# A change to a kernel

A Trainium2 kernel in raw Bass. Each change is traced through the code before it is run; then its result is given, and at the end why.

## The inputs

From the reference program:

~~~python
D_MODEL = 1024
BATCH = 1
SEQ = 1024
DEPTH = 2
DEC_BATCH = 8
DEC_SEQ = 16
PAST_LEN = 128
CHUNK = 64
N_MIXERS = 2
N_A = (DEPTH + 1) // 2
N_B = DEPTH // 2
H_A = 4
DK = D_MODEL // (2 * H_A)
DV = D_MODEL // H_A
QK_W = H_A * DK
V_W = H_A * DV
A_PROJ = 2 * QK_W + 2 * V_W + 2 * H_A
GATE_CAP = 15.0
F_BIAS = 3.0
MLP_CHUNK = 128
G_B = 4
MLP_INNER = 2 * D_MODEL
DG = MLP_INNER // G_B
D_FF = -(-8 * D_MODEL // (3 * 256)) * 256
EPS = 1e-6
kernel_name = 'hybrid_mlstm_chunkmlp_stream_step'
_drawn_inputs = setup_inputs
def setup_inputs(seed: int = 0) -> dict:
    key = jax.random.key(seed)
    ks = jax.random.split(key, 24)
    f32 = jnp.float32
    nrm = lambda k, s, sc: jax.random.normal(k, s, f32) * sc
    a_b_gate = jnp.concatenate([
        nrm(ks[8], (N_A, H_A), 0.1),
        F_BIAS + nrm(ks[9], (N_A, H_A), 0.5)], axis=-1)
    return {
        'x_prompt': nrm(ks[0], (BATCH, SEQ, D_MODEL), 1.0),
        'x_sample': nrm(ks[1], (DEC_BATCH, DEC_SEQ, D_MODEL), 1.0),
        'state_C': nrm(ks[2], (DEC_BATCH, N_A, H_A, DV, DK), 0.1),
        'state_n': nrm(ks[3], (DEC_BATCH, N_A, H_A, DK), 0.5),
        'state_m': nrm(ks[4], (DEC_BATCH, N_A, H_A), 0.5),
        'g_mix': 1.0 + nrm(ks[5], (DEPTH, D_MODEL), 0.02),
        'g_ffn': 1.0 + nrm(ks[6], (DEPTH, D_MODEL), 0.02),
        'g_final': 1.0 + nrm(ks[7], (D_MODEL,), 0.02),
        'a_w_in': nrm(ks[10], (N_A, D_MODEL, A_PROJ), D_MODEL ** -0.5),
        'a_b_gate': a_b_gate,
        'a_g_out': 1.0 + nrm(ks[11], (N_A, V_W), 0.02),
        'a_w_out': nrm(ks[12], (N_A, V_W, D_MODEL), V_W ** -0.5),
        'b_w_in': nrm(ks[13], (N_B, D_MODEL, 2 * MLP_INNER), D_MODEL ** -0.5),
        'b_g_v': 1.0 + nrm(ks[14], (N_B, MLP_INNER), 0.02),
        'b_w_s': nrm(ks[15], (N_B, G_B, MLP_CHUNK, MLP_CHUNK), MLP_CHUNK ** -0.5),
        'b_b_s': 1.0 + nrm(ks[16], (N_B, G_B, MLP_CHUNK), 0.02),
        'b_w_out': nrm(ks[17], (N_B, MLP_INNER, D_MODEL), MLP_INNER ** -0.5),
        'f_w_gu': nrm(ks[18], (DEPTH, D_MODEL, 2 * D_FF), D_MODEL ** -0.5),
        'f_w_down': nrm(ks[19], (DEPTH, D_FF, D_MODEL), D_FF ** -0.5),
    }
def setup_inputs(seed=0):
    import zlib
    import numpy as np
    out = dict(_drawn_inputs(seed))
    spreads = {}
    factors = {'g_ffn': 2.974, 'g_final': 2.865, 'a_g_out': 4.658, 'b_g_v': 2.786, 'b_b_s': 5.418}
    for name, (base, spread) in spreads.items():
        noise = np.random.default_rng([zlib.crc32(name.encode()), seed]).standard_normal(out[name].shape)
        drawn = base * np.exp(spread * noise) if base else spread * noise
        out[name] = __import__('jax').numpy.asarray(drawn.astype(out[name].dtype))
    for name, factor in factors.items():
        out[name] = (out[name] * factor).astype(out[name].dtype)
    return out
~~~

## The kernel

This version passes the check below. Parts that the changes do not touch are left out, as marked.

~~~python
from contextlib import ExitStack
import concourse.bass as bass
import concourse.mybir as mybir
from concourse.alu_op_type import AluOpType as ALU
ACT = mybir.ActivationFunctionType
F32 = mybir.dt.float32
F32R = mybir.dt.float32r
P = 128
D = 1024
KD = D // P
SEQ = 1024
DEC_B, DEC_S = 8, 16
NT = (SEQ + DEC_B * DEC_S) // P
NP = SEQ // P
TOK = NT * P
NG = 3
TG = TOK // NG
TPG = NT // NG
H, DK, DV = 4, 128, 256
QK_W, V_W = H * DK, H * DV
A_PROJ = 2 * QK_W + 2 * V_W + 2 * H
CAP = 15.0
INNER = 2 * D
NF = INNER // P
G_B = 4
FPG = NF // G_B
D_FF = 2816
# ... lines 28 to 31 left out
FREE_UNITS = 5
G_OUT, G_MIX, G_FFN, G_FINAL, G_V, G_ALL = 0, KD, 3 * KD, 5 * KD, 6 * KD, 6 * KD + NF
Q_A, Q_M, Q_WI, Q_EMT, Q_WS, Q_DECAY, NQ = 0, 1, 2, 3, 4, 5, 6
class WeightPhase:
# ... lines 36 to 40 left out
    def count(self, i, u, add=0):
        return i * self.n + (self.base + u + add)
# ... lines 43 to 46 left out
N_FFN = D_FF // (2 * P)
# ... lines 48 to 53 left out
W_BU = WeightPhase(W_BV, NF // 4, [1, 0, 2, 0], [3, 2, 3, 2])
W_BO = WeightPhase(W_BU, KD // 2, [1, 2, 0, 2], [3, 2, 3, 2])
V_ROUNDS = [range(0, 5), range(5, NT)]
V_BANK = [0, 1, 2, 3, 4, 5, 6, 7, 4]
VW = 2 * P
# ... lines 59 to 73 left out
N_DOWN = KD * NG
N_POS0, N_POS = 12, 18
POS_LAYER = N_POS0 + N_POS * (N_FFN - 1)
# ... lines 77 to 85 left out
def product(layer, i, kind, s):
    return step(i, 4, 4 * (N_FFN - 1) * layer - 4 + 2 * kind + s + 1)
def summed_left(layer, i, kind, n):
    return step(i, 8, 8 * (N_FFN - 1) * layer - 8 + 4 * kind + n)
def final_sum(layer, i, kind, s, n):
    return step(i, 12, 12 * (N_FFN - 1) * layer - 12 + 6 * kind + 3 * s + n + 1)
def loaded_raw(layer, i, which):
    return step(i, 48, 16 * (3 * N_FFN * layer + which + 1))
# ... lines 94 to 100 stand in the diff
def u_pieces(i):
    return (U_PIECES_LAST, U_FREES_LAST) if type(i) is int and i == NF // 4 - 1 else (U_PIECES, U_FREES)
def splits_after(n):
    done = sum(v for k, v in SPLITS_AFTER.items() if k < n)
    return P_ORDER[done:done + SPLITS_AFTER.get(n, 0)]
LAST_K = KD - 1
PLAIN_NORMS = [0, 2]
def hi_done(n, g, k):
    return KD * NG * PLAIN_NORMS.index(n) + BY_GROUP.index((g, k)) + 1
def lo_done(n, g, k):
    return hi_done(n, g, k)
LATE = 2 * TPG
LATE_SUMS = {12: (0, 0), 13: (0, 1), 14: (0, 2)}
LN_DVE = [NP, 0, 2, 4, 6]
LN_ACT = [1, 3, 5, 7]
TICKETS = (["s"] * 3 + ["ctr"] * 4 + ["nt"] + ["u"] * NP + ["us"] * 4 + ["un", "cfin"]
# ... lines 117 to 126 left out
def build(nc, x_prompt, x_sample, state_C, state_n, state_m, g_mix, g_ffn, g_final,
# ... lines 128 to 131 left out
    with ctx:
        def sb(name, shape, dt=F32, stack=ctx):
            return stack.enter_context(nc.sbuf_tensor(name, shape, dt))
        def sem(name):
            return ctx.enter_context(nc.semaphore(name))
# ... lines 137 to 140 left out
        ident = sb("ident", [P, P])
        ones = sb("ones", [P, P])
        gains = sb("gains", [P, G_ALL])
        r_tok = gains[:, 0:NT]
        tri = sb("tri", [P, P])
        tri_s = sb("tri_s", [P, P])
        eps_t = sb("eps_t", [P, 1])
# ... lines 148 to 157 left out
        with ExitStack() as part:
# ... lines 159 to 162 left out
            rstd_f = sb("rstd_f", [P, TOK], F32, part)
# ... lines 164 to 182 left out
        with ExitStack() as part:
# ... lines 184 to 187 left out
            v_tok = pa("v_tok", [P, NT, DV + 1])
            sig_o = pa("sig_o", [P, 2, TOK])
            dmat = pa("dmat", [P, NT, P])
# ... lines 191 to 232 left out
        with ExitStack() as part:
            vs = sb("vs", [P, NT, NF, P], F32, part)
        with ExitStack() as part:
# ... lines 236 to 248 left out
            with ExitStack() as sub:
                rstd_b = sb("rstd_b", [P, TOK], F32, sub)
# ... lines 251 to 258 left out
        ps = [ctx.enter_context(nc.psum_tensor(f"ps{b}", [P, 512], F32)) for b in range(8)]
        def bank(b, n=TG):
            return ps[b % 8][:, 0:n]
# ... lines 262 to 269 left out
        hi_split, split, used = sem("hi_split"), sem("units_split"), sem("units_used")
# ... lines 271 to 273 left out
        x_diff, x_t1, x_sums = sem("x_diff"), sem("x_t1"), sem("x_sums")
        first_mm = sem("first_mm")
        prod_mm = [sem(f"prod_mm{x}") for x in range(7)]
        p1_kept, p6_added, p5_added = sem("p1_kept"), sem("p6_added"), sem("p5_added")
        p7_added, u_added = sem("p7_added"), sem("u_added")
# ... lines 279 to 284 stand in the diff
        act_step = sem("act_step")
        pool_step = sem("pool_step")
        gt_mm, gt_act, gt_scaled, gt_tr, gate_pe, gate_dve, gate_act = (
            sem(x) for x in ("gt_mm", "gt_act", "gt_scaled", "gt_tr", "gate_pe", "gate_dve", "gate_act"))
        a_mm, a_evac, a_sig, v_mm = sem("a_mm"), sem("a_evac"), sem("a_sig"), sem("v_mm")
# ... lines 290 to 307 left out
        d_add = [sem(f"d_add{x}") for x in range(2)]
# ... lines 309 to 319 left out
        ps_hi, ps_lo = sem("ps_hi"), sem("ps_lo")
# ... lines 321 to 323 left out
        def tok(t, g):
            return t[..., g * TG:(g + 1) * TG]
# ... lines 326 to 343 left out
        def _(sp):
# ... lines 345 to 375 left out
            def head(h):
# ... lines 377 to 382 left out
                for u in (2, 3):
                    sp.wait_ge(split, W_HEADS.count(h, u, -1))
# ... lines 385 to 397 left out
                sp.dma_start(m_row, row_kept[bass.ds(h, 1), Q_M, :].to_broadcast([P, TOK])).then_inc(m_back, 16)
                sp.dma_start(qw[:, :], row_kept[bass.ds(h, 1), Q_WI, :].to_broadcast([P, TOK])).then_inc(wi_back, 16)
# ... lines 400 to 424 left out
            def ffn(layer, before):
# ... lines 426 to 442 left out
                with sp.Fori(0, N_FFN - 1) as i:
# ... lines 444 to 455 left out
            ffn(0, W_HEADS)
            sp.wait_ge(left_lo, POS_LAYER)
            b_in = b_w_in[0].rearrange("(k p) n -> p k n", p=P)
            for u in range(2 * V_GROUPS):
                sp.wait_ge(split, W_BV.count(0, u, -1))
# ... lines 461 to 467 stand in the diff
            load_u(0, 0)
            load_u(0, 1)
            sp.wait_ge(ln_stat, 1)
            sp.dma_start(w_s_in[:, :, :], b_w_s[0].rearrange("g t s -> t g s")).then_inc(b_loaded, 16)
            sp.wait_ge(bv_mm, NT * V_GROUPS)
# ... lines 473 to 478 left out
            def load_gain(q):
                if q >= 2:
                    sp.wait_ge(row_stored[q % 2], 16)
                sp.dma_start(row_buf[q % 2], b_g_v[0:1, q * RQ:(q + 1) * RQ].to_broadcast([P, RQ]))\
# ... lines 483 to 497 left out
            sp.dma_start(rstd_b[:, :], rstd_kept.to_broadcast([P, TOK])).then_inc(b_rstd_back, 16)
# ... lines 499 to 514 left out
        def _(pool):
# ... lines 516 to 557 left out
            def split_unit(phase, i, u, slot_free=None):
                r, s = phase.raw(u), phase.slots[u]
                if slot_free is None:
                    pool.wait_ge(used, phase.count(i, u, 1 + FREE_UNITS - phase.back[u]))
                else:
                    pool.wait_ge(*slot_free)
                pool.wait_ge(raw_loaded[r], phase.loads(i, u) * 16)
                nc.gpsimd.tensor_tensor(w_hi[s][:, :, :], w_raw[r][:, :, :],
                                        ones[:, :].unsqueeze(1).to_broadcast([P, KD, P]), ALU.mult)\
                    .then_inc(hi_split, 1)
                pool.wait_ge(hi_split, phase.count(i, u, 1))
                nc.gpsimd.tensor_tensor(w_lo[s][:, :, :], w_raw[r][:, :, :], w_hi[s][:, :, :].bitcast(F32),
                                        ALU.subtract).then_inc(split, 1)
# ... lines 571 to 581 left out
            def ffn(layer):
                def lower(i, pos, src):
                    pool.wait_ge(left_hi, prepared(layer, i, pos))
                    nc.gpsimd.tensor_tensor(left(layer, w_lo, pos), src, left(layer, w_hi, pos).bitcast(F32),
                                            ALU.subtract).then_inc(left_lo, 1)
# ... lines 587 to 590 left out
                with pool.Fori(0, N_FFN - 1) as i:
# ... lines 592 to 619 left out
                    for pos in range(4):
                        lower(i, 14 + pos, raw_half(pos % 2, pos // 2))
            ffn(0)
            split_unit(W_BV, 0, 0, (prod_mm[P4], 4 * (N_FFN - 1)))
            split_unit(W_BV, 0, 1, (d_mm[0], N_DOWN * (N_FFN - 1) + 2 * KD + KH))
            split_unit(W_BV, 0, 2, (d_mm[0], N_DOWN * N_FFN))
            for u in range(3, 2 * V_GROUPS):
                split_unit(W_BV, 0, u)
# ... lines 628 to 634 stand in the diff
        @block.tensor
        def _(pe):
            for _ in range(FREE_UNITS - 1):
                pe.drain().then_inc(used, 1)
            def passes(out, slot, blocks, hi, lo, first, last_one, frees=False, ready=None):
                n, total = 0, 3 * len(blocks)
                for k in blocks:
                    if ready is not None:
                        ready(k)
                    for w, x in ((w_hi, hi), (w_hi, lo), (w_lo, hi)):
                        ins = pe.matmul(out, w[slot][:, k, :], x(k), start=(first and n == 0),
                                        stop=(last_one and n == total - 1))
                        if n == 0 and frees:
                            ins.then_inc(used, 1)
                        n += 1
                return ins
            def unit_piece(phase, u, g, b, norm=None, frees=None):
                def ready(k):
                    pe.wait_ge(n_lo, lo_done(norm, g, k))
# ... lines 654 to 666 stand in the diff
                for k in range(KD):
                    pe.wait_ge(n_lo, lo_done(0, g, k))
                    for m, (w, x) in enumerate(((w_hi, xn_hi), (w_hi, xn_lo), (w_lo, xn_hi))):
                        ins = pe.matmul(bank(GATE_BANKS[g])[0:2 * H, :], w[W_GATES.slots[0]][:, k, 0:2 * H],
                                        tok(x[:, k, :], g), start=(k == 0 and m == 0), stop=(k == KD - 1 and m == 2))
                        if g == 0 and k == 0 and m == 0:
                            ins.then_inc(used, 1)
                ins.then_inc(gt_mm, 1)
            pe.wait_ge(const_ok, 1)
            for c in range(NT):
                if c == TPG:
                    pe.wait_ge(rows_loaded, 16 * 5)
                    pe.transpose(ps[6][:, 0:G_ALL], gain_rows[:, :], ident[0:G_ALL, 0:G_ALL])\
                        .then_inc(gains_turned, 1)
                if c % TPG == 0:
                    pe.wait_ge(x_loaded[c // TPG], 16 * TPG)
                if c == TPG:
                    pe.wait_ge(gains_ready, 1)
                for half in range(2):
# ... lines 686 to 688 left out
                    for k in range(4):
                        ins = pe.transpose(ps[t % 8][:, k * P:(k + 1) * P],
                                           x_in[:, c, (4 * half + k) * P:(4 * half + k + 1) * P], ident[:, :])
# ... lines 692 to 752 left out
            def head(h):
# ... lines 754 to 762 left out
                def v_half(c, half, begins):
                    u, b = 2 + half, HEAD_V_BANK[c]
                    if half == 0:
                        if c < 6:
                            pe.wait_ge(a_evac, h * 6 + (c + 1))
                        else:
                            pe.wait_ge(a_vtok, h * NT + (c - 5))
                    for k in range(KH):
                        kk = KH * half + k
                        for m, (x, w) in enumerate(((xn_hi, w_hi), (xn_lo, w_hi), (xn_hi, w_lo))):
                            ins = pe.matmul(bank(b, DV), x[:, kk, c * P:(c + 1) * P],
                                            wide(w[W_HEADS.slots[u]])[:, k, :], start=(kk == 0 and m == 0),
                                            stop=(kk == KD - 1 and m == 2))
                            if begins and k == 0 and m == 0:
                                ins.then_inc(used, 1)
                    if half == 1:
                        ins.then_inc(v_mm, 1)
                for u in range(2):
                    pe.wait_ge(split, W_HEADS.count(h, u, 1))
# ... lines 782 to 788 left out
                for rnd, tiles_ in enumerate(V_ROUNDS):
                    for half in range(2):
                        if rnd == 0:
                            pe.wait_ge(split, W_HEADS.count(h, 2 + half, 1))
# ... lines 793 to 806 left out
                pe.wait_ge(split, W_HEADS.count(h, 4, 1))
# ... lines 808 to 810 left out
                def wait_bank(t):
# ... lines 812 to 816 left out
                    elif t < HEAD_O_BANK:
                        pe.wait_ge(a_vtok, h * NT + NP - 2 + t + 1)
# ... lines 819 to 841 left out
                pe.transpose(ps[t % 8][:, 0:DEC_B], n_nat[:, :], ident[0:DEC_B, 0:DEC_B]).then_inc(t_pe, 1)
                for c in range(NP):
                    t = ticket("u", c)
                    wait_bank(t)
                    pe.matmul(bank(t, DV + 1), k_tok[:, c, :], v_tok[:, c, :], start=True, stop=True)\
                        .then_inc(t_pe, 1)
                pe.wait_ge(a_kb, h + 1)
                for j in range(2):
                    for half in range(2):
                        t = ticket("us", 2 * j + half)
                        wait_bank(t)
                        pe.matmul(ps[t % 8][:, :], v_tok[:, NP, j * P:(j + 1) * P],
# ... lines 854 to 856 left out
                pe.matmul(ps[t % 8][0:DEC_B, 0:DK], b_mem[:, :], k_tok[:, NP, :], start=True, stop=True)\
# ... lines 858 to 860 left out
                pe.wait_ge(t_dve, h * N_DVE + taken(ticket("u", NP - 1)))
                for j in range(2):
                    ins = pe.transpose(ps[t % 8][:, j * P:(j + 1) * P], state[:, NP, j * P:(j + 1) * P], ident[:, :])
                ins.then_inc(t_pe, 1)
                for c in range(NT):
                    t = ticket("pv", c)
# ... lines 867 to 877 stand in the diff
                    ins.then_inc(t_pe, 1)
                pe.wait_ge(split, W_HEADS.count(h, 5, 1))
                def o_piece(g):
                    t = ticket("o", g)
                    wait_bank(t)
                    unit_piece(W_HEADS, 5, g, t).then_inc(t_pe, 1)
                def output_turn(g):
                    pe.wait_ge(a_fac, h * 3 + (g + 2))
                    for j in range(2):
                        t = ticket("ht", 2 * g + j)
                        wait_bank(t)
                        for c in range(TPG):
                            ins = pe.transpose(bank(t)[:, c * P:(c + 1) * P],
                                               num[:, g * TPG + c, j * P:(j + 1) * P], ident[:, :])
# ... lines 892 to 898 left out
                pe.wait_ge(split, W_HEADS.count(h, 7, 1))
# ... lines 900 to 915 left out
            def ffn(layer, n, bank_free):
# ... lines 917 to 936 left out
                def sum_first(g):
                    pe.wait_ge(summed, NG * (n - 1) + g + 1)
                    pe.matmul(bank(7 - g), ones[:, :], tok(rstd_f[:, :], g), start=True, stop=True).then_inc(r_sum, 1)
                def down(i, first):
                    for g in range(NG):
# ... lines 942 to 945 left out
                        for j in range(KD):
# ... lines 947 to 950 left out
                            if m >= 8:
                                pe.wait_ge(da, step(i, N_DOWN, m + 1))
# ... lines 953 to 963 left out
                for at, (c, q) in enumerate(FIRST_GATE):
# ... lines 965 to 972 left out
                    if b > 4:
                        pe.wait_ge(r_root, NG * (n - 1) + 8 - b)
# ... lines 975 to 980 left out
                with pe.Fori(0, N_FFN - 1) as i:
                    for kind in range(2):
                        for j, s in STEPS:
# ... lines 984 to 988 left out
                            elif j == P3:
                                pe.wait_ge(p5_added, product(layer, i, kind, s))
                            elif j == P4:
                                pe.wait_ge(p7_added, product(layer, i, kind, s))
                            elif kind == 0:
                                pe.wait_ge(da, step(i, N_DOWN, 4 * s + o + 1))
# ... lines 995 to 1000 left out
            def v_half(group, tiles_, h):
                u = 2 * group + h
                pe.wait_ge(split, W_BV.count(0, u, 1))
                for c in tiles_:
                    if h == 0:
                        b = V_BANK[c]
                        if c == NT - 1:
                            pe.wait_ge(bv_gelu, NT * group + V_BANK.index(b) + 1)
                        elif group == 0:
                            pe.wait_ge(d_add[0], N_DOWN * N_FFN + b + 1)
                        else:
# ... lines 1012 to 1019 stand in the diff
                            pe.wait_ge(n_lo, lo_done(2, c // TPG, kk))
                        for m, (x, w) in enumerate(((xn_hi, w_hi), (xn_lo, w_hi), (xn_hi, w_lo))):
                            ins = pe.matmul(bank(V_BANK[c], VW), x[:, kk, c * P:(c + 1) * P],
                                            wide(w[W_BV.slots[u]])[:, k, :], start=(kk == 0 and m == 0),
                                            stop=(kk == KD - 1 and m == 2))
                            if c == tiles_[0] and k == 0 and m == 0 and tiles_ is V_ROUNDS[h]:
                                ins.then_inc(used, 1)
                    if h == 1:
                        ins.then_inc(bv_mm, 1)
            for group in range(V_GROUPS):
# ... lines 1030 to 1042 stand in the diff
            def u_piece(i, n):
                order, frees = u_pieces(i)
                u, g = order[n]
                if g == 0:
                    pe.wait_ge(split, W_BU.count(i, u, 1))
                pe.wait_ge(bu_gate, i * 12 + (n + 1))
                unit_piece(W_BU, u, g, n % 6, None, n in frees).then_inc(bu_mm, 1)
            for n in range(6):
                pe.wait_ge(bv_gelu, NT * (V_GROUPS - 1) + max(t for t in range(NT) if V_BANK[t] == n) + 1)
                u_piece(0, n)
                if n == 3:
# ... lines 1054 to 1056 left out
                    for a, src in enumerate((w_s_in, w_s_smp)):
                        for g in range(G_B):
                            ins = pe.transpose(ps[6 + a][:, g * P:(g + 1) * P], src[:, g, :], ident[:, :])
                        ins.then_inc(bw_tr, 1)
            for c in range(NT):
# ... lines 1062 to 1065 left out
                pe.wait_ge(mix_ok, 1 if c < NP else 2)
# ... lines 1067 to 1084 left out
            with pe.Fori(0, KD // 2) as i:
                for u in range(4):
                    j, a = u // 2, u % 2
                    pe.wait_ge(split, W_BO.count(i, u, 1))
                    for g in range(NG):
                        def ready(k):
                            pe.wait_ge(ps_lo, P_ORDER.index((g, KD * a + k)) + 1)
# ... lines 1092 to 1100 left out
            def late_rows(tiles_, b):
                for c in tiles_:
                    if c < TPG:
                        pe.wait_ge(summed, NG * 3 + 1)
# ... lines 1105 to 1108 left out
                    for k in range(KD):
                        if k % KH == 0:
                            pe.wait_ge(squared, NG * 3 + 2 * g + k // KH)
                        ins = pe.matmul(ps[b][:, c:c + 1], sq_late[:, g, k, at:at + P], ones[:, 0:1],
                                        start=(k == 0), stop=(k == KD - 1))
                ins.then_inc(y_sum, 1)
            pe.wait_ge(d_add[1], added + 1)
            late_rows(range(LATE), 0)
            for c in range(NT):
                for half in range(2):
                    t = 2 * c + half
                    if t < 6:
                        pe.wait_ge(d_add[1], added + 2 + t + 1)
                    else:
                        pe.wait_ge(yt_act if half else yt_dve, (t - 6) // 2 + 1)
                    pe.wait_ge(n_full, KD * (c // TPG + 1))
                    for k in range(4):
                        ins = pe.transpose(ps[2 + t % 6][:, k * P:(k + 1) * P],
                                           x_gain[:, 4 * half + k, c * P:(c + 1) * P], ident[:, :])
# ... lines 1128 to 1131 left out
        def _(act):
            def norm(n, gain, added):
                for g, k in BY_GROUP:
                    added(g, k)
                    out, says = (xn_hi, n_hi) if n < 4 else (x_gain, n_full)
                    act.activation(tok(out[:, k, :], g), tok(xT[:, k, :], g), ACT.Copy,
# ... lines 1138 to 1146 stand in the diff
                act.wait_ge(x_loaded[c // TPG], 16 * TPG)
                if c >= 2:
                    act.wait_ge(x_squared, c - 1)
                act.activation(sq_junk[c % 2], x_in[:, c, :], ACT.Square, accum_out=r_v[:, c:c + 1]).then_inc(x_squared, 1)
            for g, ahead, after in ((0, (0, 1), ()), (1, (), (2, 3, 4)), (2, (), (5, 6))):
                for c in ahead:
                    row_squares(c)
                for c in range(g * TPG, (g + 1) * TPG):
                    act.wait_ge(xt_pe, 2 * c + 2)
                    act.activation(xT[:, 4:8, c * P:(c + 1) * P],
                                   ps[(2 * c + 1) % 8][:, :].rearrange("p (k t) -> p k t", k=4), ACT.Copy)\
# ... lines 1158 to 1163 left out
                act.wait_ge(xt_dve, TPG * (g + 1))
                act.wait_ge(xt_act, TPG * (g + 1))
                for k in range(KD):
                    act.activation(tok(xn_hi[:, k, :], g), tok(xT[:, k, :], g), ACT.Copy,
                                   scale=gains[:, G_MIX + k:G_MIX + k + 1]).then_inc(n_hi, 1)
# ... lines 1169 to 1171 left out
            act.activation(r_v[:, :], r_v[:, :], ACT.Sqrt, bias=eps_t[:, :], scale=1.0 / D).then_inc(x_root, 1)
            for g in range(NG):
                act.wait_ge(row_mm, g + 1)
                act.activation(tok(rstd_a[:, :], g), bank(ROW_BANKS[g]), ACT.Copy).then_inc(row_ready, 1)
            for g in range(NG):
                act.wait_ge(gt_rms, g + 1)
                if g == 0:
                    act.wait_ge(small_loaded, 32)
                    act.activation(g_bias[:, :], g_bias[:, :], ACT.Copy, scale=1.0 / CAP).then_inc(act_step, 1)
                    act.wait_ge(act_step, 1)
                act.activation(tok(gT[0:2 * H, :], g), bank(GATE_BANKS[g])[0:2 * H, :], ACT.Tanh, bias=g_bias[:, :],
                               scale=1.0 / CAP).then_inc(gt_act, 1)
            act.wait_ge(gt_scaled, 2)
            act.activation(small[:, 1, :, :], small[:, 1, :, :], ACT.Exp, scale=-1.0).then_inc(act_step, 1)
            act.wait_ge(act_step, 2)
            act.activation(small[:, 1, :, :], small[:, 1, :, :], ACT.Ln, bias=ones[:, 0:1]).then_inc(gate_act, 1)
# ... lines 1188 to 1190 left out
            act.activation(aT[0:2 * NQ * NT, 0:2 * P], ps[7][0:2 * NQ * NT, 0:2 * P], ACT.Copy).then_inc(gate_act, 1)
            act.wait_ge(row_inverse, 1)
            act.drain().then_inc(c_stored, 1)
            with act.Fori(0, H) as h:
# ... lines 1195 to 1201 left out
                for c in range(NT):
                    if c == 0 or c == NP:
                        act.wait_ge(a_dargs, h * 2 + (1 if c < NP else 2))
                    act.activation(dmat[:, c, :], dmat[:, c, :], ACT.Exp, bias=cur[:, Q_A, c:c + 1], scale=-1.0)\
                        .then_inc(a_exp, 1)
                for k in range(4):
                    t = ticket("ctr", k)
                    act.wait_ge(t_pe, h * NTICK + t + 1)
                    act.activation(c_smp[:, 2 * k:2 * k + 2, 0:DV],
                                   ps[t % 8][:, :].rearrange("p (b v) -> p b v", b=2), ACT.Copy).then_inc(t_act, 1)
                t = ticket("nt")
                act.wait_ge(t_pe, h * NTICK + t + 1)
                act.activation(c_smp[:, :, DV], ps[t % 8][:, 0:DEC_B], ACT.Copy).then_inc(t_act, 1)
                t = ticket("cfin")
                act.wait_ge(t_dve, h * N_DVE + taken(ticket("u", NP - 1)))
                act.wait_ge(c_stored, h * 80 + 1)
                act.activation(c_out[:, 2, 0:1], state[:, NP, DV:DV + 1], ACT.Copy).then_inc(act_step, 1)
# ... lines 1219 to 1228 left out
                act.activation(nstat[:, 1, :], nstat[:, 1, :], ACT.Square, scale=EPS ** 0.5).then_inc(den_sq, 1)
                act.wait_ge(a_sqrt, h * 3 + 2)
                act.activation(nstat[:, 3, :], nstat[:, 2, :], ACT.Sqrt).then_inc(a_sqrt, 1)
# ... lines 1232 to 1235 left out
            def ffn(layer, n, gain, added, free):
                def round_left(i, pos, src, *slot_free):
                    act.wait_ge(*slot_free)
                    act.activation(left(layer, w_hi, pos), src, ACT.Copy).then_inc(left_hi, 1)
                def round_first(pos, *slot_free):
                    c, half = (pos // 2 % 2, pos % 2) if pos < 8 else (pos % 2, pos // 2 % 2)
                    act.wait_ge(f_loaded[c], 16 * (3 * N_FFN * layer + pos // 4 + 1))
                    round_left(0, pos, raw_half(c, half), *slot_free)
                def block_hi(q):
                    for k in range(KD):
                        added(LAST_GROUP[q], k)
                        act.activation(xs_hi[:, q // 2, block_of(k // KH, q), k % KH, :], quart(xT[:, k, :], q),
                                       ACT.Copy, scale=gains[:, gain + k:gain + k + 1]).then_inc(x_his, 1)
# ... lines 1249 to 1287 left out
                def keep_p1(i, kind):
                    for s in range(2):
# ... lines 1290 to 1293 left out
                        act.activation(piece_of(hg_hi32, s, 0), bank(4 * s, QT), ACT.Copy).then_inc(p1_kept, 1)
# ... lines 1295 to 1331 left out
                for g in range(NG):
                    act.wait_ge(r_sum, NG * (n - 1) + g + 1)
                    act.activation(tok(rstd_f[:, :], g), bank(7 - g), ACT.Sqrt, bias=eps_t[:, :], scale=1.0 / D)\
                        .then_inc(r_root, 1)
# ... lines 1336 to 1342 left out
                for s in range(2):
                    act.wait_ge(x_diff, 2 * layer + s + 1)
                    for k in range(KH):
                        t1 = xs_lo32[:, s, X_T1, k, :]
                        act.activation(t1, t1, ACT.Copy, scale=gains[:, gain + k:gain + k + 1]).then_inc(x_t1, 1)
# ... lines 1348 to 1367 left out
                with act.Fori(1, N_FFN - 2) as i:
                    body(i, False)
                body(N_FFN - 1, True)
            ffn(0, 1, G_FFN, adds(wd_add, 6 + 24 * (H - 1)),
                [(used, W_HEADS.end + 3), (used, W_HEADS.end + 4), (wd_mm, 24 * H)])
            norm(2, G_MIX + KD, adds(d_add[0], 8 + 24 * (N_FFN - 1)))
            act.wait_ge(y_done, 1)
            def gelu_v(group, at, n):
                act.wait_ge(bv_mm, at * NT + (n + 1) if type(at) is not int else NT * at + n + 1)
                act.activation(vs[:, n, bass.ds(group * 2, 2), :].rearrange("p f t -> p (f t)"), bank(V_BANK[n], VW),
                               ACT.Gelu_apprx_tanh, scale=r_tok[:, n:n + 1]).then_inc(bv_gelu, 1)
            for n in range(NT):
# ... lines 1380 to 1387 stand in the diff
                for n in range(NT):
                    gelu_v(i, i, n)
            act.wait_ge(ln_stat, 1)
            act.activation(rs_v[:, :, 0], mv[:, :, 1], ACT.Sqrt, bias=eps_t[:, :]).then_inc(ln_root, 1)
            act.wait_ge(ln_scale, 1)
            for c in LN_ACT:
                tile = vs[:, c, :, :].rearrange("p f t -> p (f t)")
                act.activation(tile, tile, ACT.Identity, scale=rs_v[:, c, 1:2], bias=rs_v[:, c, 2:3])\
# ... lines 1396 to 1402 left out
            for c in range(NT):
                for q in range(1, 4, 2):
                    t = 4 * c + q
                    act.wait_ge(mx_mm, t + 1)
                    if c == NP:
                        act.wait_ge(gv_done, 4)
                    act.activation(vs[:, c, FPG * q:FPG * (q + 1), :],
                                   ps[6 + t % 2][:, :].rearrange("p (f t) -> p f t", f=FPG), ACT.Copy)\
# ... lines 1411 to 1430 left out
            def finished_group(g, k):
                act.wait_ge(d_add[1], 8 + 24 * (N_FFN - 1) + KD * g + (k + 1 if k < 6 else KD))
            def late_root(b, tiles_):
                act.activation(r_tok[:, tiles_], ps[b][:, tiles_], ACT.Sqrt, bias=eps_t[:, :], scale=1.0 / D)\
                    .then_inc(y_root, 1)
            def late_squares(g, ks):
                act.activation(sq_late[:, g, ks, :], tok(xT[:, ks, :], g), ACT.Square).then_inc(squared, 1)
            for g, k in BY_GROUP:
                finished_group(g, k)
                act.activation(tok(x_gain[:, k, :], g), tok(xT[:, k, :], g), ACT.Copy,
                               scale=gains[:, G_FINAL + k:G_FINAL + k + 1]).then_inc(n_full, 1)
# ... lines 1442 to 1447 left out
            act.wait_ge(y_sum, 2)
            late_root(0, slice(0, LATE))
            late_squares(2, slice(KH, KD))
            act.wait_ge(y_done, 2)
            for c in range(NT):
                if c == LATE:
                    act.wait_ge(y_sum, 3)
                    late_root(1, slice(LATE, NT))
                    act.wait_ge(y_done, 3)
                act.wait_ge(yt_pe, 2 * c + 2)
                act.activation(y_out[:, c, D // 2:D], ps[2 + (2 * c + 1) % 6][:, :], ACT.Copy,
                               scale=r_tok[:, c:c + 1]).then_inc(yt_act, 1)
        @block.vector
        def _(dve):
# ... lines 1462 to 1467 left out
            def add_up(n, g):
# ... lines 1469 to 1473 left out
                dve.tensor_tensor(tok(ss[:, :], g), sq[:, 0, :], sq[:, 1, :], ALU.add).then_inc(summed, 1)
            def add_late(g, part):
# ... lines 1476 to 1481 left out
                else:
                    dve.tensor_tensor(tok(rstd_f[:, :], g), sq[:, 0, :], sq[:, 1, :], ALU.add).then_inc(summed, 1)
            def lower(n, gain, g, k):
                dve.wait_ge(n_hi, hi_done(n, g, k))
                dve.scalar_tensor_tensor(tok(xn_lo[:, k, :], g), tok(xT[:, k, :], g), gains[:, gain + k:gain + k + 1],
                                         tok(xn_hi[:, k, :], g).bitcast(F32), ALU.mult, ALU.subtract).then_inc(n_lo, 1)
            def block_lo(layer, gain, q, k):
                at = (slice(None), q // 2, block_of(k // KH, q), k % KH, slice(None))
                dve.wait_ge(x_his, 40 * layer + KD * q + k + 1)
                dve.scalar_tensor_tensor(xs_lo[at], quart(xT[:, k, :], q), gains[:, gain + k:gain + k + 1],
                                         xs_hi[at].bitcast(F32), ALU.mult, ALU.subtract).then_inc(x_los, 1)
            def turned(g):
# ... lines 1494 to 1501 left out
                dve.wait_ge(xt_dve, TPG * (g + 1))
# ... lines 1503 to 1505 left out
            for _ in range(8):
                dve.drain().then_inc(d_add[0], 1)
                dve.drain().then_inc(d_add[1], 1)
# ... lines 1509 to 1514 left out
            dve.reciprocal(r_v[:, :], r_v[:, :]).then_inc(row_inverse, 1)
            dve.wait_ge(row_inverse, 1)
            dve.tensor_tensor(dmat[:, :, :], ident[:, :].unsqueeze(1).to_broadcast([P, NT, P]),
                              r_v[:, :].unsqueeze(2).to_broadcast([P, NT, P]), ALU.mult).then_inc(row_diag, 1)
            def times_rms(out, b, g):
                return dve.tensor_tensor(out, bank(b), tok(rstd_a[:, :], g), ALU.mult)
            def q_evac(h, g):
                dve.wait_ge(a_mm, h * 9 + g + 1)
                dve.scalar_tensor_tensor(tok(qT[:, :], g), bank(g), float(DK) ** -0.5, tok(rstd_a[:, :], g),
                                         ALU.mult, ALU.mult).then_inc(a_evac, 1)
# ... lines 1525 to 1529 left out
            for g in range(NG):
# ... lines 1531 to 1533 left out
                dve.tensor_tensor(piece, piece, tok(rstd_a[0:2 * H, :], g), ALU.mult).then_inc(gt_rms, 1)
            dve.wait_ge(gt_act, NG)
            dve.tensor_scalar(gT[0:2 * H, :], gT[0:2 * H, :], CAP, None, ALU.mult).then_inc(gt_scaled, 1)
# ... lines 1537 to 1590 left out
            dve.memset(v_tok[:, :, DV:DV + 1], 1.0).then_inc(gate_dve, 1)
# ... lines 1592 to 1595 left out
            def head(h):
# ... lines 1597 to 1626 left out
                dve.tensor_tensor(k_blk, k_tok[:, NP, :].unsqueeze(1).to_broadcast([P, DEC_B, DK]),
                                  b_mem[:, :].unsqueeze(2).to_broadcast([P, DEC_B, DK]), ALU.mult).then_inc(a_kb, 1)
# ... lines 1629 to 1635 left out
                dve.tensor_tensor(dmat[:, NP, :], rows[:, NP, :], tri_s[:, :], ALU.add).then_inc(a_dargs, 1)
                dve.wait_ge(wi_back, h * 16 + 16)
                hlink(dve.tensor_tensor(qw[:, :], qT[:, :], qw[:, :], ALU.mult))
                for g in range(NG):
                    t = ticket("s", g)
                    dve.wait_ge(t_pe, h * NTICK + t + 1)
                    dve.wait_ge(a_exp, h * NT + TPG * (g + 1))
                    part = dmat[:, g * TPG:(g + 1) * TPG, :]
                    dve.tensor_tensor(part, part, tiles(bank(t)), ALU.mult).then_inc(t_dve, 1)
                hlink(dve.memset(state[:, 0, :], 0.0))
                for c in range(NP):
                    t = ticket("u", c)
                    dve.wait_ge(t_pe, h * NTICK + t + 1)
                    dve.scalar_tensor_tensor(state[:, c + 1, :], state[:, c, :], cur[:, Q_DECAY, c:c + 1],
                                             bank(t, DV + 1), ALU.mult, ALU.add).then_inc(t_dve, 1)
# ... lines 1651 to 1663 left out
                dve.scalar_tensor_tensor(n_nat[:, :], n_nat[:, :], nstat[0:DEC_B, 5, 0:1], ps[t % 8][0:DEC_B, 0:DK],
                                         ALU.mult, ALU.add).then_inc(t_dve, 1)
# ... lines 1666 to 1670 left out
                for c in range(NT):
                    t = ticket("pv", c)
                    dve.wait_ge(t_pe, h * NTICK + t + 1)
                    dve.tensor_copy(num[:, c, :], bank(t, DV + 1)).then_inc(t_dve, 1)
# ... lines 1675 to 1682 left out
                dve.scalar_tensor_tensor(t2, ssq, 1.0 / DV, r, ALU.mult, ALU.add).then_inc(a_sqrt, 1)
                dve.wait_ge(a_sqrt, h * 3 + 3)
                hlink(dve.reciprocal(std, std))
                for g in range(NG):
                    part = num[:, g * TPG:(g + 1) * TPG, 0:DV]
                    dve.tensor_tensor(part, part, std.unsqueeze(2)[:, g * TPG:(g + 1) * TPG, :]
                                      .to_broadcast([P, TPG, DV]), ALU.mult).then_inc(a_fac, 1)
# ... lines 1690 to 1702 left out
                for g in range(NG):
                    for j in range(2):
# ... lines 1705 to 1711 left out
                        dve.scalar_tensor_tensor(buf, bank(t), g_h[:, j:j + 1], tok(sig_o[:, j, :], g),
                                                 ALU.mult, ALU.mult).then_inc(t_dve, 1)
# ... lines 1714 to 1724 left out
            with dve.Fori(1, H - 1) as h:
# ... lines 1726 to 1728 left out
            def ffn(layer, n, gain):
# ... lines 1730 to 1734 left out
                add_up(n, 0)
                add_up(n, 1)
                lows(2)
                lows(3)
                add_up(n, 2)
# ... lines 1740 to 1746 stand in the diff
                def scale_silu(i, at, gate_at, s, o):
                    part = piece_of(hidden32, s, o)
                    dve.wait_ge(g_silu[layer], step(i, 8, gate_at + 1))
                    dve.tensor_tensor(part, part, quart(rstd_f[:, :], 2 * s + C_OF[o][1]), ALU.mult)\
                        .then_inc(s_scaled[layer], 1)
                def hidden(i, at, s, o):
                    part = piece_of(hidden32, s, o)
                    dve.wait_ge(s_scaled[layer], step(i, 8, at + 1))
                    dve.tensor_tensor(part, part, bank(4 * s + o, QT), ALU.mult).then_inc(h_full[layer], 1)
# ... lines 1756 to 1759 left out
                def add_down(i, m):
                    g, j = m // KD, m % KD
                    dve.wait_ge(d_mm[layer], step(i, N_DOWN, m + 1))
                    dve.tensor_tensor(tok(xT[:, j, :], g), tok(xT[:, j, :], g), bank(m), ALU.add)\
                        .then_inc(d_add[layer], 1)
# ... lines 1765 to 1819 left out
                def body(i):
                    before_mixer = layer == 0 and type(i) is int
# ... lines 1822 to 1862 left out
                                finish(at, s, o)
                                if kind == 1 and at > 2:
                                    hidden_lo(i, at - 1, *FINALS[at - 1])
                    hidden_lo(i, 7, *FINALS[7])
                    for m in range(N_DOWN):
# ... lines 1868 to 1877 stand in the diff
            ffn(0, 1, G_FFN)
            for g in range(NG):
# ... lines 1880 to 1889 stand in the diff
            with dve.Fori(0, V_GROUPS) as i:
                for c in range(NT):
                    dve.wait_ge(bv_gelu, i * NT + (c + 1))
                    dve.bn_stats(stat[:, c, bass.ds(i, 1), :].rearrange("p o s -> p (o s)"),
                                 vrow[:, c, bass.ds(i * VW, VW)]).then_inc(bv_stat, 1)
# ... lines 1895 to 1899 left out
            link(dve.reciprocal(rs_v[:, :, 1], rs_v[:, :, 0]))
            dve.scalar_tensor_tensor(rs_v[:, :, 2], mv[:, :, 0], -1.0, rs_v[:, :, 1], ALU.mult, ALU.mult)\
                .then_inc(ln_scale, 1)
            for c in LN_DVE:
                dve.tensor_scalar(vrow[:, c, :], vrow[:, c, :], mv[:, c, 0:1], rs_v[:, c, 1:2], ALU.subtract, ALU.mult)\
# ... lines 1905 to 1910 left out
            def scale_u(i, n):
                g = u_pieces(i)[0][n][1]
                dve.wait_ge(bu_mm, i * 12 + n + 1)
                dve.tensor_tensor(bank(n % 6), bank(n % 6), tok(rstd_b[:, :], g), ALU.mult).then_inc(bu_scaled, 1)
            def make_mix(k, t_):
# ... lines 1916 to 1918 left out
                dve.tensor_tensor(mix[:, k, :, :], ps[6 + k][:, :].rearrange("p (g t) -> p g t", g=G_B),
                                  t_[:, :].unsqueeze(1).to_broadcast([P, G_B, P]), ALU.mult).then_inc(mix_ok, 1)
# ... lines 1921 to 1932 left out
            def gate_u(i, n):
# ... lines 1934 to 1953 left out
                dve.tensor_tensor(piece, tiles(buf), tiles(bank(n % 6)), ALU.mult).then_inc(bu_gate, 1)
            for c in range(NT):
# ... lines 1956 to 1961 left out
                if c >= 7:
                    dve.wait_ge(mx_act, 2 * TPG * (c - 6))
                    dve.wait_ge(mx_dve, 2 * TPG * (c - 6))
# ... lines 1965 to 1981 left out
            for n in range(12):
                gate_u(NF // 4 - 1, n)
                for g, f in splits_after(n):
                    dve.wait_ge(ps_hi, P_ORDER.index((g, f)) + 1)
                    dve.tensor_tensor(p_lo[:, g * TPG:(g + 1) * TPG, f, :], vs[:, g * TPG:(g + 1) * TPG, f, :],
                                      tiles(tok(p_hi[:, f, :], g)).bitcast(F32), ALU.subtract).then_inc(ps_lo, 1)
# ... lines 1988 to 2002 left out
            for c in range(NT):
                if c == 0:
                    dve.wait_ge(y_root, 2)
                    dve.reciprocal(r_tok[:, 0:LATE], r_tok[:, 0:LATE]).then_inc(y_done, 1)
                    dve.wait_ge(y_done, 2)
                if c == LATE:
                    dve.wait_ge(y_root, 3)
                    dve.reciprocal(r_tok[:, LATE:NT], r_tok[:, LATE:NT]).then_inc(y_done, 1)
                    dve.wait_ge(y_done, 3)
                dve.wait_ge(yt_pe, 2 * c + 1)
                dve.tensor_scalar(y_out[:, c, 0:D // 2], ps[2 + (2 * c) % 6][:, :], r_tok[:, c:c + 1], None,
                                  ALU.mult).then_inc(yt_dve, 1)
# ... lines 2015 to 2034 left out
~~~

## The check

Each version is built for the chip and then run in the instruction-level simulator with its race detector on. The run must end, and the outputs must be finite and agree with the reference within bounds. A version can fail by a data race, a semaphore race, a deadlock, NaN or inf, wrong values, a read of memory that it has not written, or a refusal by the build. The simulator fills memory that was never written with NaN and refuses most reads of bytes that still belong to an earlier tile. The race detector takes semaphore waits and drains, with what follows from them, as order. Queue order serves between TensorE's matmuls and transposes, except in the row-tile case below; on another engine it does not order a compute instruction's write after an earlier compute instruction's read, whatever the distance. It also counts as data races, when nothing orders them, two engines on one PSUM bank and 32-partition quadrant, reads included; two matmuls from different row tiles of one tiling mode into one bank and quadrant; and two Pool instructions in which different Q7 cores both read or both write the same 16 partitions, the cores being counted from each operand's start partition. A wait on an engine's compute instruction covers its earlier compute instructions. Most reads of SBUF or PSUM bytes last written under another tensor's name are refused, padding included.

## Change 1, to the kernel above

~~~diff
--- before.py
+++ after.py
@@ -94,7 +94,7 @@
 P_ORDER = [(g, f) for a in range(2) for g in range(NG) for f in range(KD * a, KD * (a + 1))]
 BY_GROUP = [(g, k) for g in range(NG) for k in range(KD)]
 U_PIECES = [(u, g) for u in range(4) for g in range(NG)]
-U_PIECES_LAST = U_PIECES[:6] + [(u, g) for g in range(NG) for u in (2, 3)]
+U_PIECES_LAST = U_PIECES[:6] + [(2, 0), (2, 1), (3, 0), (3, 1), (2, 2), (3, 2)]
 U_FREES = [n for n, (u, g) in enumerate(U_PIECES) if g == 0]
 U_FREES_LAST = [0, 3, 6, 11]
 SPLITS_AFTER = {8: 4, 9: 4, 10: 4, 11: 36}
@@ -279,6 +279,7 @@
         squared, summed = sem("squared"), sem("summed")
         r_sum, r_root, r_ready = sem("r_sum"), sem("r_root"), sem("r_ready")
         y_sum, y_root, y_done = sem("y_sum"), sem("y_root"), sem("y_done")
+        b_diag = sem("b_diagonals")
         b_rstd_kept, b_rstd_back = sem("b_rstd_kept"), sem("b_rstd_back")
         n_full, n_hi, n_lo = sem("n_full"), sem("n_hi"), sem("n_lo")
         dve_step = sem("dve_step")
@@ -461,7 +462,7 @@
                 sp.dma_start(wide(w_raw[W_BV.raw(u)]), b_in[:, KH * (u % 2):KH * (u % 2 + 1),
                                                             INNER + u // 2 * VW:INNER + (u // 2 + 1) * VW])\
                     .then_inc(raw_loaded[W_BV.raw(u)], 16)
-            sp.wait_ge(r_ready, NG * 2)
+            sp.wait_ge(r_root, NG + NG)
             sp.dma_start(rstd_kept, rstd_b[0:1, :]).then_inc(b_rstd_kept, 16)
             def load_u(i, u):
                 load(W_BU, i, u, b_in[:, :, bass.ds(i * (4 * P) + u * P, P)])
@@ -628,7 +629,12 @@
             with pool.Fori(0, NF // 4) as i:
                 for u in range(4):
                     split_unit(W_BU, i, u)
-            with pool.Fori(0, KD // 2) as i:
+            split_unit(W_BO, 0, 0)
+            split_unit(W_BO, 0, 1, (used, W_BO.count(0, 1, 1 + FREE_UNITS - 3)))
+            pool.wait_ge(ps_lo, len(P_ORDER))
+            split_unit(W_BO, 0, 2)
+            split_unit(W_BO, 0, 3)
+            with pool.Fori(1, KD // 2) as i:
                 for u in range(4):
                     split_unit(W_BO, i, u)
             ffn(1)
@@ -654,13 +660,14 @@
                 return passes(bank(b), phase.slots[u], range(KD), lambda k: tok(xn_hi[:, k, :], g),
                               lambda k: tok(xn_lo[:, k, :], g), True, True, g == 0 if frees is None else frees,
                               None if norm is None else ready)
-            def sum_all(n, g, b=7):
-                pe.wait_ge(summed, NG * (n - 1) + g + 1)
-                pe.matmul(bank(b - g), ones[:, :], tok(rstd_b[:, :], g), start=True, stop=True).then_inc(r_sum, 1)
-            def row_sums(n, b=6):
+            def spread_all(g, b=7):
+                pe.wait_ge(b_diag, 1)
+                pe.matmul(bank(b - g), ones[:, :], vs[:, g * TPG:(g + 1) * TPG, NF - 1, :], start=True, stop=True)\
+                    .then_inc(r_sum, 1)
+            def row_sums():
                 for c in range(NT):
-                    pe.wait_ge(summed, NG * (n - 1) + c // TPG + 1)
-                    ins = pe.matmul(bank(b, NT)[:, c:c + 1], (rstd_b if n == 2 else rstd_f)[:, c * P:(c + 1) * P], ones[:, 0:1],
+                    pe.wait_ge(summed, NG + c // TPG + 1)
+                    ins = pe.matmul(ps[4][:, VW + c:VW + c + 1], rstd_b[:, c * P:(c + 1) * P], ones[:, 0:1],
                                     start=True, stop=True)
                 ins.then_inc(y_sum, 1)
             def gate_piece(g):
@@ -867,11 +874,11 @@
                     wait_bank(t)
                     if c == NP:
                         pe.wait_ge(a_qblk, h + 1)
-                    pe.matmul(bank(t, DV + 1), dmat[:, c, :], v_tok[:, c, :], start=True, stop=False)
-                    if c < NP:
+                    ins = pe.matmul(bank(t, DV + 1), dmat[:, c, :], v_tok[:, c, :], start=True, stop=(c == 0))
+                    if 0 < c < NP:
                         ins = pe.matmul(bank(t, DV + 1), qw[:, c * P:(c + 1) * P], state[:, c, :],
                                         start=False, stop=True)
-                    else:
+                    elif c == NP:
                         for b in range(DEC_B):
                             ins = pe.matmul(bank(t, DV + 1), q_blk[:, b, :], c_smp[:, b, :],
                                             start=False, stop=(b == DEC_B - 1))
@@ -1012,8 +1019,6 @@
                             pe.wait_ge(bv_gelu, NT * (group - 1) + max(t for t in range(NT) if V_BANK[t] == b) + 1)
                         if group == 1 and b >= 5:
                             pe.wait_ge(r_root, NG + 8 - b)
-                        if group == 0 and b == 7:
-                            pe.wait_ge(y_root, 1)
                     for k in range(KH):
                         kk = KH * h + k
                         if group == 0:
@@ -1030,13 +1035,12 @@
                 v_half(group, V_ROUNDS[0], 0)
                 if group == 1:
                     for g in range(NG):
-                        sum_all(2, g)
+                        spread_all(g)
                 v_half(group, V_ROUNDS[0], 1)
                 if group == 0:
-                    v_half(group, V_ROUNDS[1][0:2], 0)
-                    pe.wait_ge(d_add[0], N_DOWN * N_FFN + 8)
-                    row_sums(2, 7)
-                    v_half(group, V_ROUNDS[1][2:], 0)
+                    v_half(group, V_ROUNDS[1][0:3], 0)
+                    row_sums()
+                    v_half(group, V_ROUNDS[1][3:], 0)
                 else:
                     v_half(group, V_ROUNDS[1], 0)
                 v_half(group, V_ROUNDS[1], 1)
@@ -1138,9 +1142,9 @@
                                    scale=gains[:, gain + k:gain + k + 1]).then_inc(says, 1)
                     if k == KD - 1:
                         act.activation(sq_late[:, g, :, :], tok(xT[:, :, :], g), ACT.Square).then_inc(squared, 1)
-                act.wait_ge(y_sum, n // 2)
-                act.activation(r_tok[:, :], bank(7 if n == 2 else 6, NT), ACT.Sqrt, bias=eps_t[:, :],
-                               scale=1.0 / D).then_inc(y_root, 1)
+                act.wait_ge(y_sum, 1)
+                act.activation(r_tok[:, :], ps[4][:, VW:VW + NT], ACT.Sqrt, bias=eps_t[:, :], scale=1.0 / D)\
+                    .then_inc(y_root, 1)
             def adds(counter, base):
                 return lambda g, k: act.wait_ge(counter, base + KD * g + k + 1)
             def row_squares(c):
@@ -1380,8 +1384,7 @@
                 gelu_v(0, 0, n)
             for g in range(NG):
                 act.wait_ge(r_sum, NG + g + 1)
-                act.activation(tok(rstd_b[:, :], g), bank(7 - g), ACT.Sqrt, bias=eps_t[:, :], scale=1.0 / D)\
-                    .then_inc(r_root, 1)
+                act.activation(tok(rstd_b[:, :], g), bank(7 - g), ACT.Copy).then_inc(r_root, 1)
             for n in range(NT):
                 gelu_v(1, 1, n)
             with act.Fori(2, V_GROUPS) as i:
@@ -1740,7 +1743,7 @@
                 for g in range(NG):
                     dve.wait_ge(r_root, NG * (n - 1) + g + 1)
                     dve.reciprocal(tok(rstd_f[:, :], g), tok(rstd_f[:, :], g)).then_inc(r_ready, 1)
-                dve.wait_ge(r_ready, NG * n)
+                dve.wait_ge(r_ready, NG * (layer + 1))
                 def scale_gate(s, o):
                     dve.tensor_tensor(piece_of(hidden32, s, o), bank(4 * s + o, QT),
                                       quart(rstd_f[:, :], 2 * s + C_OF[o][1]), ALU.mult).then_inc(g_scaled[layer], 1)
@@ -1868,10 +1871,11 @@
                         add_down(i, m)
                         if layer == 1 and type(i) is int and m in LATE_SUMS:
                             add_late(*LATE_SUMS[m])
-                        if before_mixer and m > 0:
+                        if before_mixer and 0 < m <= 2 * KD:
                             lower(2, G_MIX + KD, *BY_GROUP[m - 1])
                     if before_mixer:
-                        lower(2, G_MIX + KD, *BY_GROUP[-1])
+                        for k in range(KD):
+                            lower(2, G_MIX + KD, NG - 1, k)
                 with dve.Fori(0, N_FFN - 2) as i:
                     body(i)
                 body(N_FFN - 1)
@@ -1880,10 +1884,10 @@
                 add_up(2, g)
             dve.wait_ge(y_root, 1)
             dve.reciprocal(r_tok[:, :], r_tok[:, :]).then_inc(y_done, 1)
-            for g in range(NG):
-                dve.wait_ge(r_root, NG + g + 1)
-                dve.reciprocal(tok(rstd_b[:, :], g), tok(rstd_b[:, :], g)).then_inc(r_ready, 1)
-            dve.wait_ge(r_ready, NG * 2)
+            dve.wait_ge(y_done, 1)
+            dve.tensor_tensor(vs[:, :, NF - 1, :], ident[:, :].unsqueeze(1).to_broadcast([P, NT, P]),
+                              r_tok[:, :].unsqueeze(2).to_broadcast([P, NT, P]), ALU.mult).then_inc(b_diag, 1)
+            dve.wait_ge(r_root, NG + NG)
             for _ in range(6):
                 dve.drain().then_inc(bu_gate, 1)
             vrow = vs[:, :, :, :].rearrange("p c f t -> p c (f t)")
~~~

### Trace

1. The hunks in order.
 - U_PIECES_LAST: the last six (unit, group) pairs are reordered; U_FREES_LAST stays [0, 3, 6, 11].
 - A new semaphore `b_diag`.
 - SP waits `r_root` 6 in place of `r_ready` 6 before storing row 0 of `rstd_b`.
 - Pool: W_BO iteration 0 is peeled, with one altered `used` wait and a wait on `ps_lo`.
 - PE: `sum_all` becomes `spread_all`, which reads vs block 15; `row_sums` moves from bank 7 to bank 4, columns 256..264.
 - PE head: the c=0 state product is dropped.
 - PE v_half: the `y_root` wait of bank 7 goes. The group-0 order becomes tiles 5, 6, 7, then `row_sums`, then tile 8.
 - ACT: the root reads ps[4]; `rstd_b` is filled by Copy.
 - DVE: the `r_ready` target becomes NG*(layer+1); the lowers of group 2 come after the adds; a diagonal write replaces three reciprocals.

2. Unit order. `passes` increments `used` at a piece's first matmul. Pieces 6..11 are now (2,0),(2,1),(3,0),(3,1),(2,2),(3,2). Index 6 begins unit 2 after unit 1's piece 5. Index 11 follows (2,2) at 10, so its increment still means that unit 2 is finished. `if g == 0` waits the split at 6 for unit 2 and at 8 for unit 3, both before g=1. Banks n % 6 and the counts of `bu_mm` and `bu_gate` go by position, and `scale_u` takes g from the same list. The first twelve P_ORDER entries, split after n = 8, 9 and 10, have f < 8 and come from i = 0 and 1. The ACT lines that raise `ps_hi` for f = 14 and 15 are left out, so their wait cannot be checked.

3. Pool: may W_BO unit 1 take slot 2 earlier? The slot sequence is BU 1,0,2,0 and then BO 1,2,0,2. BO unit 1's former holder is BU unit 2, three units back. `used` starts at 4, so unit j with back 3 needs j+3, and count(0,1,3) is exactly that: BU unit 3's increment, made at piece 11. Unit 2's reads precede it in PE order, and matmuls complete in program order by the Trainium skill's TensorE page. Units 2 and 3 keep their old waits (slot 0 three back, slot 2 two back).

4. Can `ps_lo` reach 48 while Pool waits? len(P_ORDER) = 2*3*8 = 48 and SPLITS_AFTER sums to 4+4+4+36 = 48. DVE makes these after the U pieces, whose splits Pool issued earlier, so no printed line makes them need BO units 2 and 3. The loop `Fori(1, KD // 2)` supplies i = 1..3, since `act.Fori(2, V_GROUPS)` on eight groups shows an exclusive end. No cycle appears.

5. Head product, c = 0. `hlink(dve.memset(state[:, 0, :], 0.0))` makes the dropped term zero. For c=0 the single matmul has start and stop and carries `t_pe`; c=1..7 end with qw×state, and c=8 with eight q_blk matmuls. Each trip still increments once.

6. DVE lowers. With 0 < m <= 16 the loop lowers BY_GROUP[0..15], then k=0..7 of group 2: 24 in the same order, so `lo_done` holds. The final adds m=16..23 need no lower, and ACT's group-2 rounding waits only on `d_add`. Each lower waits `n_hi`, which ACT raises after the matching add; that also closes DVE's read of its own xT write.

7. `row_sums` on bank 4: who else is there? Tile 4 waited for `d_add[0]` 264+5; with the 8 initial drains that is the add of m=20, the last FFN reader of bank 4. Tile 4's two halves end before `row_sums`, so the start flags, which clear written-bits over the whole bank by the skill's PSUM page, break no open group, and data in columns 0..255 stays. Does ACT's gelu of tile 4 read the bank while PE writes the sums? ACT runs norm(2) first, waiting `y_sum` 1, and then `act.wait_ge(y_done, 1)`. Every gelu therefore follows the sums.

8. Is the ACT root's read of ps[4] finished before tile 8 starts there? Tile 8 waits `bv_gelu` NT*0 + 4 + 1 = 5, which ACT reaches after the root and after tile 4's gelu. Tiles 5..7 use banks 5..7, each with its own `d_add` wait (272 for b=7), so the removed `d_add` and `y_root` waits protect nothing now. `row_sums` waits `summed` 4..6 from add_up(2,g). The slices of V_ROUNDS[1] with h=0 never matched `tiles_ is V_ROUNDS[h]`, so `used` is unchanged.

9. The diagonal. DVE waits `y_root` 1, takes the reciprocal of r_tok, waits `y_done` 1 and writes vs[:, c, 15, j] = ident*r_tok[c]. The sum over partitions with `ones` gives r_tok of token j on every partition, already inverted, so Copy replaces Sqrt and reciprocal. All operands are fp32 SBUF; PE reads 3×128 = 384 columns into one bank, within 512.

10. Are the bytes of vs block 15 free then? `y_root` follows `y_sum`, a PE instruction behind all FFN matmuls and behind the `summed` of DVE's last sums, which covers DVE's own earlier reads of FFN buffers. ACT's own FFN work precedes `y_root`. PE reads the bytes under the name vs after `b_diag`. Only gelu group 7 writes block 15 next; ACT has passed `r_sum` 6 by then. The waits on old output stores are left out, though the PE chain includes the splits and loads of W_BV.

11. `spread_all` writes banks 7, 6, 5 after group 1's round 0, half 0. Have group 0's gelus of tiles 5..7 finished reading? Tile 4 of group 1 waits `bv_gelu` max(4, 8)+1 = 9, all of group 0. Afterwards tiles 5, 6, 7 wait `r_root` 6, 5, 4, matching ACT's reading order 7, 6, 5.

12. `rstd_b`: PE's row_sums read precedes `r_sum`, so ACT's Copy is ordered after it. SP and DVE wait `r_root` 6 = 3 + 3, after the third Copy. `r_ready` now gets 3 per FFN layer, so layer 1 reaches 6 = NG*(1+1). `r_root` for n=3 still starts at 7. No other `r_ready` wait is printed.

13. Weighing: no printed access is unordered and no count falls short. The riskiest new access is the sums' use of bank 4 beside tile 4, closed by `act.wait_ge(y_done, 1)` on one side and tile 8's `bv_gelu` wait of 5 on the other. What remains is the unseen `ps_hi` wait against the new unit order. The forecast is a pass.

Verdict before the run: it passes the check (chance of passing: 80 in 100).

### Result

The version passed the check. It also gave the right result on a Trainium2 chip.

## Why change 1 passed

A near version deadlocked:

~~~text
DeadlockException: Deadlock detected!
simulate(): machine quiescent with 17 timeline(s) still parked — deadlock:
  core 0 I-10993: parked on SemWait { wait: SyncWait { sync_type: semaphore, id: 200, ant_name: Some("g_scaled1"), wait_mode: sem_ge_imm, wait_value: Some(1), wait_reg: None }, receive_overhead_ns: 8 }
  core 0 I-1103: parked on SemWait { wait: SyncWait { sync_type: semaphore, id: 121, ant_name: Some("left_hi"), wait_mode: sem_ge_imm, wait_value: Some(201), wait_reg: None }, receive_overhead_ns: 35 }
[cut]
~~~

From that version to this one:

~~~diff
--- before.py
+++ after.py
@@ -1744,5 +1744,5 @@
                     dve.wait_ge(r_root, NG * (n - 1) + g + 1)
                     dve.reciprocal(tok(rstd_f[:, :], g), tok(rstd_f[:, :], g)).then_inc(r_ready, 1)
-                dve.wait_ge(r_ready, NG * n)
+                dve.wait_ge(r_ready, NG * (layer + 1))
                 def scale_gate(s, o):
                     dve.tensor_tensor(piece_of(hidden32, s, o), bank(4 * s + o, QT),
~~~

The rule comes from the code: a wait on a counter must match the increments left. `r_ready` used to get three from each FFN and three from the mixer's `dve.reciprocal(tok(rstd_b[:, :], g), ...)`. The change removes the mixer's three, so after layer 1's own reciprocals the total is 3 + 3 = 6.

The line that keeps this right is `dve.wait_ge(r_ready, NG * (layer + 1))`: 3 in layer 0, 6 in layer 1.

The near version kept `NG * n`. The layer 1 call is left out, but n = 2 belongs to the mixer and the late sums use `NG * 3`, so n is likely 3 and the target 9. Vector then stops before `scale_gate`, whose first increment is on `g_scaled[layer]`. The message fits: I-10993 waits for `g_scaled1` to reach 1, and I-1103 waits for `left_hi` 201, likely downstream. The Vector wait itself is not in the uncut lines.

SP's former `r_ready` wait moved rightly to `r_root` 6, raised by layer 0's three roots and the three Copies that fill `rstd_b`. Layer 1's roots still count 7 to 9, because the mixer's Copies keep incrementing `r_root`; so only `r_ready` needed a new target.

The trace in hindsight. The forecast was right. Step 12 decided it: "`r_ready` now gets 3 per FFN layer, so layer 1 reaches 6" recounts as 3 + 3, equal to NG*(1+1), which is exactly where the near version hung. Step 13 ranked bank 4 as riskiest; step 8's `bv_gelu` 5 and step 7's `y_done` 1 do close that.

Recounted: 264 + 5 = 269 less 8 drains is 261, the add of m=20; `used` j+3; 48 splits; `r_root` 6, 5, 4.

Step 2's `ps_hi` order and step 10's old output stores rested on left-out lines; the pass settles both for the simulator. Step 12's n=3 also rests on a call not printed.

To carry over. When a change removes instructions that increment a cumulative semaphore, recount every later wait on it, including waits in a function shared by several layers whose target is computed from an argument.
